# A change to a kernel

A Trainium2 kernel in raw Bass for eight cores. Each change is traced through the code before it is run; then its result is given, and at the end why.

## The inputs

From the reference program:

~~~python
D_MODEL = 1024
BATCH = 8
SEQ = 4096
DEPTH = 1
N_META = 16
BLOCK = 128
WINDOW = 128
HEAD_DIM = 64
A_HEADS = D_MODEL // 256
A_V_DIM = 2 * HEAD_DIM
A_WIDTH = A_HEADS * A_V_DIM
B_HEADS = D_MODEL // 128
B_KV_HEADS = max(1, B_HEADS // 4)
B_GROUP = B_HEADS // B_KV_HEADS
B_WIDTH = B_HEADS * HEAD_DIM
D_FF = -(-8 * D_MODEL // (3 * 256)) * 256
EPS = 1e-6
QA_W = A_HEADS * 2 * HEAD_DIM
KA_W = A_HEADS * 2 * HEAD_DIM
VA_W = A_WIDTH
QB_W = B_WIDTH
KB_W = B_KV_HEADS * HEAD_DIM
VB_W = B_KV_HEADS * HEAD_DIM
GATE_W = D_MODEL
PROJ_W = QA_W + KA_W + VA_W + QB_W + KB_W + VB_W + 2 * GATE_W
def setup_inputs(seed: int = 0) -> dict:
    key = jax.random.key(seed)
    ks = jax.random.split(key, 20)
    def w(k, shape, fan_in):
        return jax.random.normal(k, shape, jnp.float32) * (fan_in ** -0.5)
    def gain(k, shape):
        return 1.0 + 0.02 * jax.random.normal(k, shape, jnp.float32)
    return {
        "x": jax.random.normal(ks[0], (BATCH, SEQ, D_MODEL), jnp.float32),
        "meta_tokens": jax.random.normal(ks[1], (N_META, D_MODEL), jnp.float32),
        "norm_mix": gain(ks[2], (DEPTH, D_MODEL)),
        "w_in": w(ks[3], (DEPTH, D_MODEL, PROJ_W), D_MODEL),
        "lambda_q1": 0.1 * jax.random.normal(ks[4], (DEPTH, HEAD_DIM), jnp.float32),
        "lambda_k1": 0.1 * jax.random.normal(ks[5], (DEPTH, HEAD_DIM), jnp.float32),
        "lambda_q2": 0.1 * jax.random.normal(ks[6], (DEPTH, HEAD_DIM), jnp.float32),
        "lambda_k2": 0.1 * jax.random.normal(ks[7], (DEPTH, HEAD_DIM), jnp.float32),
        "subln_gain": gain(ks[8], (DEPTH, A_V_DIM)),
        "sink_logits": 0.5 * jax.random.normal(ks[9], (DEPTH, B_HEADS), jnp.float32),
        "w_branch_a": w(ks[10], (DEPTH, A_WIDTH, D_MODEL), A_WIDTH),
        "w_branch_b": w(ks[11], (DEPTH, B_WIDTH, D_MODEL), B_WIDTH),
        "w_out": w(ks[12], (DEPTH, D_MODEL, D_MODEL), D_MODEL),
        "norm_ffn": gain(ks[13], (DEPTH, D_MODEL)),
        "w_ff_gate": w(ks[14], (DEPTH, D_MODEL, D_FF), D_MODEL),
        "w_ff_up": w(ks[15], (DEPTH, D_MODEL, D_FF), D_MODEL),
        "w_ff_down": w(ks[16], (DEPTH, D_FF, D_MODEL), D_FF),
        "norm_final": gain(ks[17], (D_MODEL,)),
    }
~~~

## The kernel

This version passes the check below. Parts that the changes do not touch are left out, as marked.

~~~python
import numpy as np
import ml_dtypes
import concourse.bass as bass
import concourse.mybir as mybir
from concourse.bass_utils import run_bass_kernel_spmd
F32 = mybir.dt.float32
BF16 = mybir.dt.bfloat16
AF = mybir.ActivationFunctionType
ALU = mybir.AluOpType
AX = mybir.AxisListType
D = 1024
SEQ = 4096
NMETA = 16
L = SEQ + NMETA
DFF = 2816
PROJ_W = 4352
EPS = 1e-6
LAMBDA_INIT = 0.8 - 0.6 * 1.0
SLOPE_A = [2.0 ** (-2.0 * (i + 1)) for i in range(4)]
SLOPE_B = [2.0 ** (-1.0 * (i + 1)) for i in range(8)]
NEG = -8.0 * 30000.0 * 16.0
THR = 60.0
HEADS = (3, 2, 1, 0)
NW = 9
UNITS = 42
SBUF_LO, SBUF_HI = 16512, 229344
class Arena:
    def __init__(self, nc, base, limit):
        self.nc = nc
        self.off = base
        self.limit = limit
        self.n = 0
    def alloc(self, name, shape, dt):
        nbytes = int(np.prod(shape[1:])) * (2 if dt == BF16 else 4)
        o = (self.off + 63) // 64 * 64
        assert o + nbytes <= self.limit, (name, o, nbytes, self.limit)
        self.off = o + nbytes
        self.n += 1
        return self.nc.alloc_sbuf_tensor_at(f"{name}_{self.n}", list(shape), dt, offset=o)
def make_consts():
    kl = np.arange(128, dtype=np.float64)[:, None]
    cst = np.zeros((128, 288), np.float64)
# ... lines 43 to 63 left out
def first_order():
    jobs, order = [], []
    def job(kind, t, i, on):
        jobs.append(dict(j=len(jobs), kind=kind, t=t, i=i, on=on))
        order.append(("job", jobs[-1]))
# ... lines 69 to 93 left out
    count = {"a": 0, "v": 0}
# ... lines 95 to 101 left out
    for T in range(8):
# ... lines 103 to 130 left out
def kv_range(T, h):
    slope = SLOPE_A[h]
    blocks = ([j for j in range(0, 4 * T) if slope * (128.0 * (4 * T - j - 1) + 1.0) < THR] + list(range(4 * T, 4 * T + 4))
              + [j for j in range(4 * T + 4, 32) if slope * (128.0 * (j - 4 * T - 4) + 1.0) < THR])
    return min(blocks), max(blocks) + 1
# ... lines 136 to 145 left out
        for br in range(2):
            yield "Y", T, f, br
    for blk in range(4):
        for half in range(2):
# ... lines 150 to 159 left out
    for half in range(2):
        for blk in range(4):
            for k in range(6):
                yield "dn", T, half, blk, k
def ring_job(step):
    k = step[0]
    if k == "G":
        return step[:4], step[4] == 0, step[4] == 1
    if k == "W":
        return step[:4], step[4] == 0, step[4] == 1
    if k == "gu":
        return step[:4], step[4] == 0, step[4] == 1
    if k == "dn":
        return step[:4], step[4] == 0, step[4] == 5
    if k in ("Y", "tr", "yt", "bt"):
        return step, True, True
    return None, False, False
class Order:
    def __init__(self, tiles):
        self.tiles = tiles
        self.steps = []
        self.at = dict(pe=0.0, act=0.0, dve=0.0, pool=0.0)
        self.ready = {("q", 0): 20.0}
        self.bank = [0.0, 0.0]
        self.jobs = 0
        self.of = {}
        self.later = []
        self.done = set()
    def run(self, engine, need, cost):
        t = max([self.at[engine]] + [self.ready.get(n, 0.0) for n in need]) + cost
        self.at[engine] = t
        return t
    def claim(self, name):
        self.of[name] = self.jobs % 2
        self.jobs += 1
    def emit(self, st):
        self.steps.append(st)
        self.done.add(st if st[0] not in "sv" else (st[0], st[1]["n"]))
        k, rd = st[0], self.ready
        if k == "s":
            it = st[1]
            n = it["n"]
            rd["s"] = self.run("pe", [("half", n - 1)], 0.84 if it.get("ty", -1) >= 0 else 0.41) + 0.15
            for half in range(2):
                if it["bias"]:
                    rd["b"] = self.run("dve", ["s"], 0.7) + 0.1
                rd["p", n] = self.run("act", ["b" if it["bias"] else "s", ("pv", n - 2)], 0.6) + 0.12
                if half == 0:
                    rd["half", n] = rd["p", n]
        elif k == "v":
            it = st[1]
            n = it["n"]
            rd["pv", n] = self.run("pe", [("p", n)] + ([("g", it["grp"] - 1)] if it["first"] else []), 0.455) + 0.15
            if it["last"] and it["br"] == "A":
                rd["g", it["grp"]] = self.run("dve", [("pv", n)] + (["accfree"] if it["first_group"] else []),
                                              1.4 if it["gname"] == "diag" else 1.85) + 0.1
                if it["last_group"]:
                    self.later += [("fin", it["T"], it["h"], kk) for kk in range(5)] + [("yt", it["T"], it["h"])]
            elif it["last"]:
                rd["g", it["grp"]] = rd["bt", it["i"]] = self.run("dve", [("pv", n)], 1.4) + 0.1
                self.later.append(("bt", it["T"], it["i"]))
# ... lines 221 to 285 left out
        k, rd = st[0], self.ready
# ... lines 287 to 312 left out
    def needs(self, st):
        k = st[0]
        if k == "yt":
            return [("yt", st[1], st[2])]
        if k == "bt":
            return [("bt", st[2])]
        if k == "Y":
            return [("sg", st[1], st[2])]
        if k == "W":
            return [("m", st[1]), ("x", st[1], st[2])]
        if k == "tr":
            return [("hs", st[1], st[2])]
        if k == "gu" and st[2:] == (0, 0, 0):
            return [("mT", st[1])]
        if k == "dn" and st[2] == 0 and st[3] == 0:
            return [("hid", st[1])]
        return []
# ... lines 330 to 339 left out
            if it["tile_start"] and it["T"] == 1:
# ... lines 341 to 345 left out
        elif k in ("yt", "bt"):
# ... lines 347 to 355 left out
        elif k == "tr":
            return ("rs", st[1], st[2]) in done
        elif k == "sq":
            return st[1] == 0 or ("fsq", st[1] - 1, 3) in done
        elif k == "rs":
            m = st[1] * 4 + st[2]
            return m < 2 or ("tr", (m - 2) // 4, (m - 2) % 4) in done
        return True
    def when(self, st):
        k, rd = st[0], self.ready
        if k == "s":
            it = st[1]
            need = [("half", it["n"] - 1)] + ([("q", it["T"])] if it["tile_start"] else [])
        elif k == "v":
            it = st[1]
            need = [("p", it["n"])] + ([("g", it["grp"] - 1)] if it["first"] else [])
        elif k == "fin":
            need = [(None, ("rr", st[1], st[2]), None, ("sq", st[1], st[2]), ("ss", st[1], st[2]))[st[3]]]
        elif k == "sq":
            need = [("W", st[1], st[2])]
        elif k == "fsq":
            need = [("dn", st[1], st[2])]
        elif k in ("rs", "fo", "lx"):
            need = [st]
        else:
            name, first, last = ring_job(st)
            need = self.needs(st)
            if first:
                rd["bank"] = self.bank[self.jobs % 2]
                need = need + ["bank"]
        return max([0.0] + [rd.get(n, 0.0) for n in need])
    def build(self):
        att = []
        items = [it for tile in self.tiles for it in tile]
        for it in items:
            att.append(("s", it))
            if it["n"] > 0:
                att.append(("v", items[it["n"] - 1]))
        att.append(("v", items[-1]))
        fill = [st for T in range(-1, 8) for st in fill_steps(T)]
        weight = [0.0]
        for k, it in att:
# ... lines 398 to 400 left out
        for i, (k, it) in enumerate(att):
            T = it["T"]
# ... lines 403 to 405 left out
        for T in range(-1, 8):
# ... lines 407 to 460 left out
    jobs = {}
# ... lines 462 to 484 left out
def build_nc():
    nc = bass.Bass("TRN2", target_bir_lowering=False)
    def din(name, shape, dt=F32):
        return nc.dram_tensor(name, list(shape), dt, kind="ExternalInput").ap()
# ... lines 489 to 507 left out
    out = nc.dram_tensor("out", [SEQ, D], F32, kind="ExternalOutput").ap()
    w_scr = nc.dram_tensor("w_scr", [UNITS, 128, 2048], BF16, kind="Internal").ap()
    k_scr = nc.dram_tensor("k_scr", [4, 128, 4096], BF16, kind="Internal").ap()
    v_scr = nc.dram_tensor("v_scr", [4, 128, 32, 129], BF16, kind="Internal").ap()
    qa_scr = nc.dram_tensor("qa_scr", [8, 128, 4, 512], BF16, kind="Internal").ap()
    qb_scr = nc.dram_tensor("qb_scr", [8, 128, 4, 512], BF16, kind="Internal").ap()
    g_scr = nc.dram_tensor("g_scr", [64, 128, 2, 512], F32, kind="Internal").ap()
    PSF = nc.alloc_psum_tensor("psf", [128, 8 * 512], F32)
    PS3 = PSF.ap().rearrange("p (b n) -> p b n", n=512)
    def bank(i):
        return PS3[:, i, :]
    def bankb(i):
        return PSF.ap()[:, i * 512:(i + 1) * 512].bitcast(BF16)
    A = Arena(nc, SBUF_LO, SBUF_HI)
    ident = A.alloc("ident", [128, 128], BF16)
    cst = A.alloc("cst", [128, 288], F32)
# ... lines 524 to 538 left out
    KV_K = [A.alloc("kvk", [128, 4096], BF16) for _ in range(2)]
    KV_V = [A.alloc("kvv", [128, 32, 129], BF16) for _ in range(2)]
# ... lines 541 to 543 left out
    Pt = [A.alloc("Pt", [128, 2, 512], BF16) for _ in range(2)]
    wtab = A.alloc("wtab", [128, 896], F32)
    bwt = A.alloc("bwt", [128, 3, 2, 512], BF16)
# ... lines 547 to 570 left out
    G = Arena(nc, area_g, SBUF_HI)
# ... lines 572 to 575 left out
    B = Arena(nc, area_g, SBUF_HI)
# ... lines 577 to 588 left out
    H = Arena(nc, hid_at, B.off)
# ... lines 590 to 592 left out
    QT = [QT0, QT1]
# ... lines 594 to 596 left out
    def sem(name):
        return nc.alloc_semaphore(name)
# ... lines 599 to 605 left out
    t_first, a_first, v_first = sem("t_first"), sem("a_first"), sem("v_first")
    d_kst, d_vst, d_qst, d_scr = sem("d_kst"), sem("d_vst"), [sem("d_qst0"), sem("d_qst1")], [sem(f"d_scr{i}") for i in range(4)]
    d_tab, d_q, d_kv = sem("d_tab"), [sem("d_q0"), sem("d_q1")], [sem("d_kv0"), sem("d_kv1")]
    t_s, v_b, a_p, t_pv, v_g = sem("t_s"), sem("v_b"), sem("a_p"), sem("t_pv"), sem("v_g")
    v_y = sem("v_y")
    t_job, a_free, v_free = sem("t_job"), sem("a_free"), sem("v_free")
# ... lines 612 to 615 left out
    jobs1, order1, count1 = first_order()
    NJ1 = len(jobs1)
    tiles = attention_items()
    steps = Order(tiles).build()
    ring, ring_no = ring_tables(steps)
    NCONST = 9
    GLAST = ring["G", 7, 7, 1]["j"]
    first_b = min(it["grp"] for it in tiles[0] if it["br"] == "B")
    def block_rows(kb):
        return 16 if kb == 0 else 128
    def oreg(s, qb):
        ri = qb * 2 + s
        return 3 + ri // 3, (ri % 3) * 129, ri
    def sbank(n, half):
        return (2 * n + half) % 3
    def rbank(name):
        return 6 + ring[name]["j"] % 2
    def freed(name):
        return ring[name]["free"][1]
    def gate_slot(T, f):
        if f in (0, 7):
            return 0, 2 * T + (1 if f == 0 else 2)
        return f, T + 1
    def unit(T, kind, *a):
        if kind == "Y":
            f, br = a
            return T * UNITS + (f // 4) * 2 + br
        if kind == "W":
            half, part = a
            return T * UNITS + 4 + half * 2 + part
        if kind == "gu":
            f, sel = a
            return T * UNITS + 8 + f // 2 * 2 + sel
        half, k = a
        return T * UNITS + 30 + half * 6 + k
    def scr_group(u):
        return 0 if u < 8 else 1 if u < 18 else 2 if u < 30 else 3
    SCR_ALL = (8, 10, 12, 12)
    def units_done(st):
        if st[0] == "Y" and st[2] in (3, 7):
            return [unit(st[1], "Y", st[2], st[3])]
        if st[0] == "W" and st[2] == 3 and st[4] == 1:
            return [unit(st[1], "W", st[3], 0), unit(st[1], "W", st[3], 1)]
        if st[0] == "gu" and st[2] % 2 == 1 and st[4] == 1:
            return [unit(st[1], "gu", st[2], st[3])]
        if st[0] == "dn" and st[3] == 3:
            return [unit(st[1], "dn", st[2], st[4])]
        return []
    def program_tensor(pe):
        pe.wait_ge(d_id, 32)
        seen = set()
        for what, arg in order1:
# ... lines 668 to 695 left out
            if jb["j"] >= 6:
                back = jobs1[jb["j"] - 6]
                if back["on"] == "a":
                    pe.wait_ge(a_first, back["done"])
                else:
                    pe.wait_ge(v_first, back["done"])
            for c in range(8):
                if kind == "K":
# ... lines 704 to 724 left out
                    ins = pe.matmul(bank(b)[:16, 0:128], lhsT=Zm[:, c, :], rhs=Wkvb[:, c, 128:256],
                                    start=(c == 0), stop=(c == 7))
                elif kind == "Q":
                    ins = pe.matmul(bank(b), lhsT=Wq[:, c, i * 128:(i + 1) * 128], rhs=Zt[t][:, c, :],
                                    start=(c == 0), stop=(c == 7))
                else:
                    ins = pe.matmul(bank(b), lhsT=Wqb[:, c, i * 128:(i + 1) * 128], rhs=Zt[t][:, c, :],
                                    start=(c == 0), stop=(c == 7))
            ins.then_inc(t_first, 1)
        pe.wait_ge(d_wg, 64)
        def claim(name):
            j = ring[name]["j"]
            if j >= 2:
                on, count = ring_no[j - 2]["free"]
                if on == "a":
                    pe.wait_ge(a_free, count)
                else:
                    pe.wait_ge(v_free, count)
        def weights(u):
            pe.wait_ge(d_w[u % NW], 16 * (u // NW + 1))
            return Wr[u % NW]
        for st in steps:
            k = st[0]
            if k == "s":
                it = st[1]
                n, T, rows, blk = it["n"], it["T"], it["rows"], it["blk"]
                if n == 0:
                    pe.wait_ge(a_first, count1["a"])
                    pe.wait_ge(v_first, count1["v"])
                if it["br"] == "B" and it["grp"] == first_b:
                    pe.wait_ge(d_tab, 32)
                if it["tile_start"]:
                    pe.wait_ge(d_q[T % 2], 32 * (T // 2 + 1))
                if it["head_start"]:
                    pe.wait_ge(d_kv[it["kv"] % 2], 32 * (it["kv"] // 2 + 1))
                if n > 0:
                    pe.wait_ge(a_p, 2 * n - 1)
                if it["br"] == "A":
                    kt = Kmeta[:, it["h"], :] if blk < 0 else KV_K[it["kv"] % 2][:, blk * 128:(blk + 1) * 128]
                    for s in range(2):
                        ins = pe.matmul(PS3[:rows, sbank(n, s), :], lhsT=kt[s * 64:(s + 1) * 64, :],
                                        rhs=QT[T % 2][s * 64:(s + 1) * 64, it["h"], :], start=True, stop=True)
                else:
                    c0 = 0 if blk < 0 else 16 + 128 * blk
                    q0 = (it["i"] % 4) * 128
                    if blk >= 0:
                        for g in range(2):
                            pe.matmul(PS3[:, sbank(n, g), :], lhsT=ident[:, :], rhs=bwt[:, it["ty"], g, :],
                                      start=True, stop=False, skip_group_check=True)
                    for g in range(2):
                        ins = pe.matmul(PS3[:rows, sbank(n, g), :].rearrange("p (r q) -> p r q", q=128),
                                        lhsT=KTb[g * 64:(g + 1) * 64, c0:c0 + rows],
                                        rhs=QTb[T % 2][g * 64:(g + 1) * 64, :, q0:q0 + 128], start=(blk < 0), stop=True,
                                        skip_group_check=True)
                ins.then_inc(t_s, 1)
            elif k == "v":
                it = st[1]
                n, rows, blk = it["n"], it["rows"], it["blk"]
                pe.wait_ge(a_p, 2 * n + 2)
                if it["first"] and it["grp"] > 0:
                    pe.wait_ge(v_g, it["grp"])
                if it["br"] == "A":
                    va = Vmeta[:rows, it["h"], :] if blk < 0 else KV_V[it["kv"] % 2][:, blk, :]
                    for qb in range(4):
                        for s in range(2):
                            ob, oo, ri = oreg(s, qb)
                            ins = pe.matmul(PS3[:, ob, oo:oo + 129], lhsT=Pt[n % 2][:rows, s, qb * 128:(qb + 1) * 128],
                                            rhs=va, start=(it["first"] and ri % 3 == 0), stop=it["last"],
                                            skip_group_check=True)
                else:
                    for g in range(2):
                        for r in range(4):
                            ins = pe.matmul(PS3[:, 3 + g, r * 65:(r + 1) * 65],
                                            lhsT=Pt[n % 2][:rows, g, r * 128:(r + 1) * 128], rhs=Vb[:rows, blk + 1, g, :],
                                            start=(it["first"] and r == 0), stop=it["last"], skip_group_check=True)
                ins.then_inc(t_pv, 1)
            elif k == "yt":
                T, h = st[1:]
                claim(st)
                pe.wait_ge(v_y, T * 4 + HEADS.index(h) + 1)
                for qb in range(4):
                    ins = pe.transpose(out=bankb(rbank(st))[:, qb * 128:(qb + 1) * 128], in_=ybf4[:, qb, :],
                                       identity=ident[:, :])
                ins.then_inc(t_job, 1)
            elif k == "bt":
# ... lines 810 to 888 left out
    def program_scalar(act):
        def square_in(kb):
            rows = block_rows(kb)
            act.wait_ge(d_xt[kb % 4], 16 * (kb // 4 + 1))
            if kb > 0:
                act.wait_ge(a_sq, kb)
            act.activation(out=junk[:rows, :], in_=xt[kb % 4][:rows, :], func=AF.Square, scale=1.0 / 32.0,
                           accum_out=stt[:rows, kb % 4, 0:1]).then_inc(a_sq, 1)
        square_in(0)
        square_in(1)
        for what, arg in order1:
            if what == "turn":
                if arg + 2 < 33:
                    square_in(arg + 2)
                if arg == 20:
                    act.wait_ge(d_const, 16 * NCONST)
                    act.activation(out=esink[:], in_=esink[:], func=AF.Exp).then_inc(a_lam, 1)
                    act.wait_ge(v_lam, 2)
                    act.activation(out=lams[:, 2:4], in_=lams[:, 0:2], func=AF.Exp).then_inc(a_lam, 1)
                continue
            jb = arg
# ... lines 910 to 913 left out
            if kind == "Q":
                if i == 0 and t > 0:
                    act.wait_ge(d_qst[0], 16 * t)
                act.activation(out=qst[0][:, i, :], in_=bank(b), func=AF.Copy).then_inc(a_first, 1)
            elif kind == "QB":
                if i == 0 and t > 0:
                    act.wait_ge(d_qst[1], 16 * t)
                act.activation(out=qst[1][:, i, :], in_=bank(b), func=AF.Copy).then_inc(a_first, 1)
            elif kind == "VB":
                act.activation(out=Vb[:, 1 + 4 * t + i, :, 0:64], in_=bank(b)[:, 0:128].rearrange("p (g d) -> p g d", d=64),
                               func=AF.Copy).then_inc(a_first, 1)
            elif kind == "Km":
                act.activation(out=Kmeta[:, i, :], in_=bank(b)[:, 0:16], func=AF.Copy).then_inc(a_first, 1)
            else:
                act.activation(out=KTb[:, 0:16], in_=bank(b)[:, 0:16], func=AF.Copy).then_inc(a_first, 1)
        for st in steps:
            k = st[0]
            if k == "s":
                it = st[1]
                n, rows, T, blk = it["n"], it["rows"], it["T"], it["blk"]
                if n >= 2:
                    act.wait_ge(t_pv, n - 1)
                for half in range(2):
                    if it["bias"]:
                        act.wait_ge(v_b, 2 * it["nb"] + half + 1)
                    elif half == 0:
                        act.wait_ge(t_s, n + 1)
                    if it["br"] == "A" and it["gname"] != "diag":
                        h = it["h"]
                        col = h * 32 + (4 * T - blk) if it["gname"] == "below" else 128 + h * 32 + (blk - 4 * T - 4)
                        act.activation(out=Pt[n % 2][:, half, :], in_=PS3[:, sbank(n, half), :], func=AF.Exp, scale=0.125,
                                       bias=cst[:, col:col + 1]).then_inc(a_p, 1)
                    else:
                        act.activation(out=Pt[n % 2][:rows, half, :], in_=PS3[:rows, sbank(n, half), :], func=AF.Exp,
                                       scale=0.125).then_inc(a_p, 1)
            elif k == "G" and st[4] == 1:
                t, f, br, part = st[1:]
                q = t * 8 + f
                act.wait_ge(t_job, ring[st[:4]]["j"] + 1)
                g = 2 * q + br
                if g >= 4:
                    act.wait_ge(d_gst[g % 4], 16 * (g // 4))
                act.activation(out=gst[g % 4][:, :], in_=bank(rbank(st[:4])), func=AF.Tanh, scale=0.5).then_inc(a_free, 1)
            elif k == "sq":
                T, blk = st[1:]
                m = T * 4 + blk
                act.wait_ge(v_free, freed(("W", T, blk, 1)))
# ... lines 961 to 967 left out
            elif k == "gu" and st[3] == 0 and st[4] == 1:
                T, f = st[1:3]
                act.wait_ge(t_job, ring[st[:4]]["j"] + 1)
                if T * 22 + f >= 2:
                    pT, pf = divmod(T * 22 + f - 2, 22)
                    act.wait_ge(v_free, freed(("gu", pT, pf, 1)))
                act.activation(out=tg[f % 2][:, :], in_=bank(rbank(st[:4])), func=AF.Tanh, scale=0.5).then_inc(a_tg, 1)
            elif k == "fsq":
                T, blk = st[1:]
# ... lines 977 to 983 left out
    def program_vector(ve):
        nch = [0]
        def chain(ins):
            ins.then_inc(v_chain, 1)
            nch[0] += 1
        ve.wait_ge(d_id, 32)
        def norm_in(kb):
            rows = block_rows(kb)
            ve.wait_ge(p_rs, kb + 1)
            if kb >= 2:
                ve.wait_ge(t_tr, kb - 1)
            ve.tensor_scalar(out=xs[kb % 2][:rows, :], in0=xt[kb % 4][:rows, :], scalar1=stt[:rows, 4 + kb % 4, 0:1],
                             scalar2=None, op0=ALU.mult).then_inc(v_xs, 1)
        norm_in(0)
        ve.wait_ge(p_ones, 3)
        for what, arg in order1:
            if what == "turn":
# ... lines 1001 to 1007 left out
                ve.tensor_tensor(out=zt, in0=pv[:, :, 0:rows],
                                 in1=gmix[:, :].unsqueeze(2).broadcast_to([128, 8, rows]), op=ALU.mult).then_inc(v_zh, 1)
                if kb == 20:
                    ve.wait_ge(d_const, 16 * NCONST)
# ... lines 1012 to 1015 left out
                    for i in range(2):
                        ve.wait_ge(v_chain, 2 + i)
                        ve.tensor_reduce(out=lams[:, i:i + 1], in_=lamj[:, i, :], axis=AX.X, op=ALU.add).then_inc(v_lam, 1)
                    ve.wait_ge(a_lam, 2)
                    chain(ve.tensor_tensor(out=lams[:, 5:6], in0=lams[:, 3:4], in1=lams[:, 2:3], op=ALU.subtract))
# ... lines 1021 to 1028 left out
            if kind == "K":
                if i == 0 and t > 0:
                    ve.wait_ge(d_kst, 16 * t)
                ve.tensor_copy(out=kst[:, i, :], in_=bank(b)).then_inc(v_first, 1)
            elif kind == "KB":
                ve.tensor_copy(out=KTb[:, 16 + 512 * t:16 + 512 * (t + 1)], in_=bank(b)).then_inc(v_first, 1)
            elif kind == "V":
                if i == 0 and t > 0:
                    ve.wait_ge(d_vst, 16 * t)
                ve.tensor_copy(out=vst[:, :, i, 0:128], in_=bank(b).rearrange("p (h n) -> p h n", n=128)).then_inc(v_first, 1)
            elif kind == "Vm":
                ve.tensor_copy(out=Vmeta[:16, :, 0:128],
                               in_=bank(b)[:16, :].rearrange("p (h n) -> p h n", n=128)).then_inc(v_first, 1)
            else:
                ve.tensor_copy(out=Vb[:16, 0, :, 0:64],
                               in_=bank(b)[:16, 0:128].rearrange("p (g d) -> p g d", d=64)).then_inc(v_first, 1)
        ve.wait_ge(d_tab, 32)
        flat = acc[:].rearrange("p r c -> p (r c)")
        for st in steps:
            k = st[0]
            if k == "s" and st[1]["bias"]:
                it = st[1]
                ve.wait_ge(t_s, it["n"] + 1)
                for s in range(2):
                    sb = PS3[:, sbank(it["n"], s), :]
                    off = 384 - 128 * (it["blk"] - 4 * it["T"])
                    ve.scalar_tensor_tensor(out=sb, in0=wtab[:, off:off + 512], scalar=-8.0 * SLOPE_A[it["h"]],
                                            in1=sb, op0=ALU.mult, op1=ALU.add).then_inc(v_b, 1)
            elif k == "v" and st[1]["last"] and st[1]["br"] == "A":
                it = st[1]
                gname, h = it["gname"], it["h"]
                ve.wait_ge(t_pv, it["n"] + 1)
                if it["grp"] > 0:
                    ve.wait_ge(v_g, it["grp"])
                hn = it["T"] * 4 + HEADS.index(h)
                if it["first_group"] and hn > 0:
                    ve.wait_ge(p_acc, hn)
                    ve.wait_ge(v_rr, hn)
                if gname == "diag":
                    pieces = [(3, 0, 0, 387, 0), (4, 0, 3, 387, 0), (5, 0, 6, 258, 0)]
                else:
                    pieces = [(3, 0, 0, 258, 0), (3, 258, 2, 129, 1), (4, 0, 3, 129, 1), (4, 129, 4, 258, 2), (5, 0, 6, 258, 3)]
                base = 256 if gname == "below" else 272
                for ob, oo, ri, w, qb in pieces:
                    cap = cst[:, base + h * 4 + qb:base + h * 4 + qb + 1]
                    src = PS3[:, ob, oo:oo + w]
                    dst = flat[:, ri * 129:ri * 129 + w]
                    if it["first_group"] and gname == "diag":
                        ins = ve.tensor_copy(out=dst, in_=src)
                    elif it["first_group"]:
                        ins = ve.tensor_scalar(out=dst, in0=src, scalar1=cap, scalar2=None, op0=ALU.mult)
                    elif gname == "diag":
                        ins = ve.tensor_tensor(out=dst, in0=src, in1=dst, op=ALU.add)
                    else:
                        ins = ve.scalar_tensor_tensor(out=dst, in0=src, scalar=cap, in1=dst, op0=ALU.mult, op1=ALU.add)
                ins.then_inc(v_g, 1)
            elif k == "v" and st[1]["last"]:
                it = st[1]
                i = it["i"]
                ve.wait_ge(t_pv, it["n"] + 1)
                ov = PS3[:, 3:5, 0:260].rearrange("p g (r e) -> p g r e", e=65)
                chain(ve.tensor_tensor(out=d8[:, 0, :].rearrange("p (g r) -> p g r", g=2), in0=ov[:, :, :, 64],
                                       in1=esink[:, :].rearrange("p (g r) -> p g r", g=2), op=ALU.add))
                ve.wait_ge(v_chain, nch[0])
                chain(ve.reciprocal(out=d8[:, 1, :], in_=d8[:, 0, :]))
                ve.wait_ge(v_chain, nch[0])
                if i >= 2:
                    ve.wait_ge(t_job, ring["bt", (i - 2) // 4, i - 2]["j"] + 1)
                for g in range(2):
                    ins = ve.tensor_tensor(out=ybb[i % 2][:, g * 256:(g + 1) * 256].rearrange("p (r d) -> p r d", d=64),
                                           in0=ov[:, g, :, 0:64],
                                           in1=d8[:, 1, g * 4:(g + 1) * 4].unsqueeze(2).broadcast_to([128, 4, 64]), op=ALU.mult)
                ins.then_inc(v_g, 1)
            elif k == "fin":
                T, h, kk = st[1:]
                hn = T * 4 + HEADS.index(h)
                if kk == 0:
# ... lines 1106 to 1110 left out
                    ve.wait_ge(v_chain, nch[0])
                    ve.tensor_scalar(out=rn4[:, :], in0=rr8[:, :, 1], scalar1=neglam, scalar2=None, op0=ALU.mult).then_inc(v_rr, 1)
                elif kk == 3:
                    ve.wait_ge(p_sq, hn + 1)
                    ve.tensor_reduce(out=ss4[:, 0, :], in_=t4[:, :, :], axis=AX.X, op=ALU.add).then_inc(v_ss, 1)
                elif kk == 4:
                    ve.wait_ge(p_ss, hn + 1)
                    if hn > 0:
                        ve.wait_ge(t_job, ring["yt", (hn - 1) // 4, HEADS[(hn - 1) % 4]]["j"] + 1)
                    for qb in range(4):
                        ins = ve.scalar_tensor_tensor(out=ybf4[:, qb, :], in0=yv4[:, qb, :], scalar=ss4[:, 1, qb:qb + 1],
                                                      in1=subln[:, :], op0=ALU.mult, op1=ALU.mult)
                    ins.then_inc(v_y, 1)
            elif k == "yt":
                T, h = st[1:]
                ve.wait_ge(t_job, ring[st]["j"] + 1)
                if T > 0:
                    ve.wait_ge(t_job, ring["Y", T - 1, 7, 1]["j"] + 1)
                ve.tensor_copy(out=yT[:, h, :], in_=bankb(rbank(st))[:, 0:512]).then_inc(v_free, 1)
            elif k == "bt":
                T, i = st[1:]
                ve.wait_ge(t_job, ring[st]["j"] + 1)
                ve.tensor_copy(out=yT[:, 4:8, (i % 4) * 128:(i % 4 + 1) * 128],
                               in_=bankb(rbank(st))[:, 0:512].rearrange("p (c t) -> p c t", t=128)).then_inc(v_free, 1)
            elif k == "Y":
                T, f, br = st[1:]
                slot, use = gate_slot(T, f)
                ve.wait_ge(t_job, ring[st]["j"] + 1)
                if br == 0:
                    ve.wait_ge(d_sg[slot], 16 * use)
                ve.scalar_tensor_tensor(out=sgG[slot][:, br, :], in0=sgG[slot][:, br, :], scalar=1.0, in1=bank(rbank(st)),
                                        op0=ALU.add, op1=ALU.mult).then_inc(v_free, 1)
            elif k == "W" and st[4] == 1:
                T, blk, half = st[1:4]
                ve.wait_ge(t_job, ring[st[:4]]["j"] + 1)
                ve.wait_ge(d_x[blk], 16 * (T + 1))
                ve.scalar_tensor_tensor(out=h1[:, blk, half * 512:(half + 1) * 512], in0=bank(rbank(st[:4])), scalar=0.5,
                                        in1=h1[:, blk, half * 512:(half + 1) * 512], op0=ALU.mult, op1=ALU.add).then_inc(v_free, 1)
            elif k == "rs":
                T, blk = st[1:]
                m = T * 4 + blk
                ve.wait_ge(p_rs2, m + 1)
                if m >= 2:
                    ve.wait_ge(t_job, ring["tr", (m - 2) // 4, (m - 2) % 4]["j"] + 1)
                ve.tensor_scalar(out=hsb[blk % 2][:, :], in0=h1[:, blk, :], scalar1=stt[:, blk, 2:3], scalar2=None,
                                 op0=ALU.mult).then_inc(v_hs, 1)
            elif k == "tr":
                T, blk = st[1:]
                pv = bankb(rbank(st)).rearrange("p (c t) -> p c t", t=128)
                ve.wait_ge(t_job, ring[st]["j"] + 1)
                ve.tensor_tensor(out=mT[:, :, blk * 128:(blk + 1) * 128], in0=pv[:, :, :],
                                 in1=gffn[:, :].unsqueeze(2).broadcast_to([128, 8, 128]), op=ALU.mult).then_inc(v_free, 1)
            elif k == "gu" and st[3] == 1 and st[4] == 1:
                T, f = st[1:3]
                gate, up = ("gu", T, f, 0), ("gu", T, f, 1)
                ve.wait_ge(a_tg, T * 22 + f + 1)
                ve.scalar_tensor_tensor(out=tg[f % 2][:, :], in0=tg[f % 2][:, :], scalar=1.0, in1=bank(rbank(gate)),
                                        op0=ALU.add, op1=ALU.mult).then_inc(v_free, 1)
                ve.wait_ge(t_job, ring[up]["j"] + 1)
                ve.wait_ge(v_free, freed(gate))
                ve.tensor_tensor(out=hidT[:, f, :], in0=tg[f % 2][:, :], in1=bank(rbank(up)), op=ALU.mult).then_inc(v_free, 1)
            elif k == "dn" and st[4] == 5:
                T, half, blk = st[1:4]
                ve.wait_ge(t_job, ring[st[:4]]["j"] + 1)
                ve.scalar_tensor_tensor(out=h1[:, blk, half * 512:(half + 1) * 512], in0=bank(rbank(st[:4])), scalar=0.5,
                                        in1=h1[:, blk, half * 512:(half + 1) * 512], op0=ALU.mult, op1=ALU.add).then_inc(v_free, 1)
            elif k == "fo":
                T, blk = st[1:]
                ve.wait_ge(p_rsf, T * 4 + blk + 1)
                ve.scalar_tensor_tensor(out=h1[:, blk, :], in0=h1[:, blk, :], scalar=stt[:, 4 + blk, 2:3], in1=gfin[:, :],
                                        op0=ALU.mult, op1=ALU.mult).then_inc(v_o, 1)
    def program_gpsimd(po):
        nch = [0]
        def root(dst, src, eps):
            po.tensor_scalar(out=src, in0=src, scalar1=eps, scalar2=None, op0=ALU.add).then_inc(p_chain, 1)
            nch[0] += 1
            po.wait_ge(p_chain, nch[0])
            return po.tensor_tensor(out=dst, in0=src, in1=mhalf[:src.shape[0], 0:src.shape[1]], op=ALU.pow)
# ... lines 1189 to 1206 left out
        def load_wg(j):
            po.dma_start(out=Wg[:, :, j * 512:(j + 1) * 512],
                         in_=w_in[:, 2304 + j * 512:2304 + (j + 1) * 512].rearrange("(c p) n -> p c n", p=128)).then_inc(d_wg, 16)
# ... lines 1210 to 1233 left out
        for kb in range(33):
            rows = block_rows(kb)
            po.wait_ge(a_sq, kb + 1)
            root(stt[:rows, 4 + kb % 4, 0:1], stt[:rows, kb % 4, 0:1], EPS).then_inc(p_rs, 1)
            if 2 <= kb < 6:
                load_weights(kb - 2)
# ... lines 1240 to 1243 left out
        def load_q(T):
            po.dma_start(out=QT[T % 2][:], in_=qa_scr[T]).then_inc(d_q[T % 2], 16)
            po.dma_start(out=QTb[T % 2][:], in_=qb_scr[T]).then_inc(d_q[T % 2], 16)
        def load_kv(kv):
            T, h = kv // 4, HEADS[kv % 4]
            b0, b1 = kv_range(T, h)
            po.dma_start(out=KV_K[kv % 2][:, b0 * 128:b1 * 128], in_=k_scr[h][:, b0 * 128:b1 * 128]).then_inc(d_kv[kv % 2], 16)
            po.dma_start(out=KV_V[kv % 2][:, b0:b1, :], in_=v_scr[h][:, b0:b1, :]).then_inc(d_kv[kv % 2], 16)
        po.wait_ge(t_first, NJ1)
        po.wait_ge(a_first, count1["a"])
        po.wait_ge(v_first, count1["v"])
        po.wait_ge(v_zh, 33)
        po.wait_ge(d_kst, 128)
# ... lines 1257 to 1262 left out
        for st in steps:
# ... lines 1264 to 1272 left out
            elif k == "G" and st[3:] == (1, 1):
                if st[1:3] == (0, 7):
                    po.wait_ge(t_job, ring[st[:4]]["j"] + 1)
                    load_q(1)
                if st[2] % 2 == 1 and st[1] > 0 and 7 + st[1] * 4 + st[2] // 2 < 30:
                    cast_unit(7 + st[1] * 4 + st[2] // 2)
            elif k == "fin" and st[3] == 1:
# ... lines 1280 to 1283 left out
                po.tensor_tensor(out=yv4[:, :, :], in0=accv[:, :, 0, 0:128],
                                 in1=rr8[:, :, 0].unsqueeze(2).broadcast_to([128, 4, 128]), op=ALU.mult).then_inc(p_chain, 1)
                nch[0] += 1
                po.tensor_tensor(out=t4[:, :, :], in0=accv[:, :, 1, 0:128],
                                 in1=rn4[:, :].unsqueeze(2).broadcast_to([128, 4, 128]), op=ALU.mult).then_inc(p_acc, 1)
            elif k == "fin" and st[3] == 2:
                hn = st[1] * 4 + HEADS.index(st[2])
                po.wait_ge(p_chain, nch[0])
                po.wait_ge(p_acc, hn + 1)
                po.tensor_tensor(out=yv4[:, :, :], in0=yv4[:, :, :], in1=t4[:, :, :], op=ALU.add).then_inc(p_chain, 1)
                nch[0] += 1
                po.wait_ge(p_chain, nch[0])
                po.tensor_tensor(out=t4[:, :, :], in0=yv4[:, :, :], in1=yv4[:, :, :], op=ALU.mult).then_inc(p_sq, 1)
            elif k == "fin" and st[3] == 3:
                hn = st[1] * 4 + HEADS.index(st[2])
# ... lines 1299 to 1310 left out
            elif k == "Y" and st[3] == 1:
# ... lines 1312 to 1315 left out
                po.wait_ge(v_free, freed(st))
                po.tensor_tensor(out=mT[:, f, :], in0=sgG[slot][:, 0, :], in1=sgG[slot][:, 1, :], op=ALU.add).then_inc(p_m, 1)
    def program_sync(sp):
        def load_block(kb):
            if kb >= 4:
                sp.wait_ge(v_xs, kb - 3)
            sp.dma_start(out=xt[kb % 4][:, :], in_=x[(kb - 1) * 128:kb * 128, :]).then_inc(d_xt[kb % 4], 16)
        sp.dma_start(out=xt[0][:16, :], in_=meta).then_inc(d_xt[0], 16)
        load_block(1)
        sp.dma_start(out=ident[:], in_=ident_d).then_inc(d_id, 16)
        load_block(2)
        sp.dma_start(out=gmix[:], in_=n_mix.rearrange("(c p) -> p c", p=128), allow_slow_non_contiguous=True).then_inc(d_id, 16)
        load_block(3)
        load_block(4)
        def load_consts():
            sp.dma_start(out=cst[:], in_=cst_d).then_inc(d_const, 16)
            sp.dma_start(out=gffn[:], in_=n_ffn.rearrange("(c p) -> p c", p=128), allow_slow_non_contiguous=True).then_inc(d_const, 16)
            sp.dma_start(out=gfin[:], in_=n_fin.partition_broadcast(128)).then_inc(d_const, 16)
            sp.dma_start(out=subln[:], in_=subln_d.partition_broadcast(128)).then_inc(d_const, 16)
            sp.dma_start(out=esink[:], in_=sink_d.partition_broadcast(128)).then_inc(d_const, 16)
            for i in range(4):
                sp.dma_start(out=lamt[:, i, :], in_=lam_in[i].partition_broadcast(128)).then_inc(d_const, 16)
        for what, arg in order1:
# ... lines 1339 to 1346 left out
            if kind == "K" and i == 3:
                sp.wait_ge(v_first, jb["done"])
                sp.dma_start(out=k_scr[:, :, 512 * t:512 * (t + 1)].rearrange("h p n -> p h n"), in_=kst[:]).then_inc(d_kst, 16)
            elif kind == "V" and i == 3:
                sp.wait_ge(v_first, jb["done"])
                sp.dma_start(out=v_scr[:, :, 4 * t:4 * t + 4, :].rearrange("h p k n -> p h k n"), in_=vst[:]).then_inc(d_vst, 16)
            elif kind == "Q" and i == 3:
# ... lines 1354 to 1368 left out
        def load_unit(u):
            w = u % UNITS
            n = 1024 if w in (35, 41) else 2048
            if u < UNITS:
                sp.wait_ge(d_scr[scr_group(u)], 16 * SCR_ALL[scr_group(u)])
            sp.dma_start(out=Wr[u % NW][:, 0:n], in_=w_scr[w][:, 0:n]).then_inc(d_w[u % NW], 16)
        def load_gates(T, f):
            slot = gate_slot(T, f)[0]
            sp.dma_start(out=sgG[slot][:], in_=g_scr[T * 8 + f]).then_inc(d_sg[slot], 16)
        def load_x(T, blk):
            m = T * 4 + blk
            sp.dma_start(out=h1[:, blk, :], in_=x[128 * m:128 * (m + 1), :]).then_inc(d_x[blk], 16)
        nu = 0
        for st in steps:
# ... lines 1383 to 1408 left out
            elif k == "Y" and st[2:] == (1, 1):
                T = st[1]
                sp.wait_ge(p_m, 8 * T + 1)
                load_gates(T, 7)
            elif k == "W" and st[2:] == (0, 1, 1) and st[1] < 7:
                T = st[1]
# ... lines 1415 to 1438 left out
        for blk in range(4):
# ... lines 1440 to 1450 left out
    cst, wt, bw, ident = make_consts()
# ... lines 1452 to 1467 left out
~~~

## The check

Each version is built for the chip and then run in the instruction-level simulator with its race detector on. The run must end, and the outputs must be finite and agree with the reference within bounds. A version can fail by a data race, a semaphore race, a deadlock, NaN or inf, wrong values, a read of memory that it has not written, or a refusal by the build. The simulator fills memory that was never written with NaN and refuses most reads of bytes that still belong to an earlier tile. The race detector takes semaphore waits and drains, with what follows from them, as order. Queue order serves between TensorE's matmuls and transposes, except in the row-tile case below; on another engine it does not order a compute instruction's write after an earlier compute instruction's read, whatever the distance. It also counts as data races, when nothing orders them, two engines on one PSUM bank and 32-partition quadrant, reads included; two matmuls from different row tiles of one tiling mode into one bank and quadrant; and two Pool instructions in which different Q7 cores both read or both write the same 16 partitions, the cores being counted from each operand's start partition. A wait on an engine's compute instruction covers its earlier compute instructions. Most reads of SBUF or PSUM bytes last written under another tensor's name are refused, padding included.

## Change 1, to the kernel above

~~~diff
--- before.py
+++ after.py
@@ -180,7 +180,7 @@
         self.steps = []
         self.at = dict(pe=0.0, act=0.0, dve=0.0, pool=0.0)
         self.ready = {("q", 0): 20.0}
-        self.bank = [0.0, 0.0]
+        self.bank = [0.0, 0.0, 0.0]
         self.jobs = 0
         self.of = {}
         self.later = []
@@ -190,7 +190,7 @@
         self.at[engine] = t
         return t
     def claim(self, name):
-        self.of[name] = self.jobs % 2
+        self.of[name] = self.jobs % 3
         self.jobs += 1
     def emit(self, st):
         self.steps.append(st)
@@ -199,13 +199,10 @@
         if k == "s":
             it = st[1]
             n = it["n"]
-            rd["s"] = self.run("pe", [("half", n - 1)], 0.84 if it.get("ty", -1) >= 0 else 0.41) + 0.15
-            for half in range(2):
-                if it["bias"]:
-                    rd["b"] = self.run("dve", ["s"], 0.7) + 0.1
-                rd["p", n] = self.run("act", ["b" if it["bias"] else "s", ("pv", n - 2)], 0.6) + 0.12
-                if half == 0:
-                    rd["half", n] = rd["p", n]
+            rd["s"] = self.run("pe", [("p", n - 1)], 0.84 if it.get("ty", -1) >= 0 else 0.41) + 0.15
+            if it["bias"]:
+                rd["b"] = self.run("dve", ["s"], 1.4) + 0.1
+            rd["p", n] = self.run("act", ["b" if it["bias"] else "s", ("pv", n - 2)], 1.07) + 0.12
         elif k == "v":
             it = st[1]
             n = it["n"]
@@ -365,7 +362,7 @@
         k, rd = st[0], self.ready
         if k == "s":
             it = st[1]
-            need = [("half", it["n"] - 1)] + ([("q", it["T"])] if it["tile_start"] else [])
+            need = [("p", it["n"] - 1)] + ([("q", it["T"])] if it["tile_start"] else [])
         elif k == "v":
             it = st[1]
             need = [("p", it["n"])] + ([("g", it["grp"] - 1)] if it["first"] else [])
@@ -381,7 +378,7 @@
             name, first, last = ring_job(st)
             need = self.needs(st)
             if first:
-                rd["bank"] = self.bank[self.jobs % 2]
+                rd["bank"] = self.bank[self.jobs % 3]
                 need = need + ["bank"]
         return max([0.0] + [rd.get(n, 0.0) for n in need])
     def build(self):
@@ -625,11 +622,9 @@
         return 16 if kb == 0 else 128
     def oreg(s, qb):
         ri = qb * 2 + s
-        return 3 + ri // 3, (ri % 3) * 129, ri
-    def sbank(n, half):
-        return (2 * n + half) % 3
+        return 2 + ri // 3, (ri % 3) * 129, ri
     def rbank(name):
-        return 6 + ring[name]["j"] % 2
+        return 5 + ring[name]["j"] % 3
     def freed(name):
         return ring[name]["free"][1]
     def gate_slot(T, f):
@@ -734,8 +729,11 @@
         pe.wait_ge(d_wg, 64)
         def claim(name):
             j = ring[name]["j"]
-            if j >= 2:
-                on, count = ring_no[j - 2]["free"]
+            if j == 0:
+                pe.wait_ge(a_first, count1["a"])
+                pe.wait_ge(v_first, count1["v"])
+            if j >= 3:
+                on, count = ring_no[j - 3]["free"]
                 if on == "a":
                     pe.wait_ge(a_free, count)
                 else:
@@ -758,21 +756,21 @@
                 if it["head_start"]:
                     pe.wait_ge(d_kv[it["kv"] % 2], 32 * (it["kv"] // 2 + 1))
                 if n > 0:
-                    pe.wait_ge(a_p, 2 * n - 1)
+                    pe.wait_ge(a_p, n)
                 if it["br"] == "A":
                     kt = Kmeta[:, it["h"], :] if blk < 0 else KV_K[it["kv"] % 2][:, blk * 128:(blk + 1) * 128]
                     for s in range(2):
-                        ins = pe.matmul(PS3[:rows, sbank(n, s), :], lhsT=kt[s * 64:(s + 1) * 64, :],
+                        ins = pe.matmul(PS3[:rows, s, :], lhsT=kt[s * 64:(s + 1) * 64, :],
                                         rhs=QT[T % 2][s * 64:(s + 1) * 64, it["h"], :], start=True, stop=True)
                 else:
                     c0 = 0 if blk < 0 else 16 + 128 * blk
                     q0 = (it["i"] % 4) * 128
                     if blk >= 0:
                         for g in range(2):
-                            pe.matmul(PS3[:, sbank(n, g), :], lhsT=ident[:, :], rhs=bwt[:, it["ty"], g, :],
+                            pe.matmul(PS3[:, g, :], lhsT=ident[:, :], rhs=bwt[:, it["ty"], g, :],
                                       start=True, stop=False, skip_group_check=True)
                     for g in range(2):
-                        ins = pe.matmul(PS3[:rows, sbank(n, g), :].rearrange("p (r q) -> p r q", q=128),
+                        ins = pe.matmul(PS3[:rows, g, :].rearrange("p (r q) -> p r q", q=128),
                                         lhsT=KTb[g * 64:(g + 1) * 64, c0:c0 + rows],
                                         rhs=QTb[T % 2][g * 64:(g + 1) * 64, :, q0:q0 + 128], start=(blk < 0), stop=True,
                                         skip_group_check=True)
@@ -780,7 +778,7 @@
             elif k == "v":
                 it = st[1]
                 n, rows, blk = it["n"], it["rows"], it["blk"]
-                pe.wait_ge(a_p, 2 * n + 2)
+                pe.wait_ge(a_p, n + 1)
                 if it["first"] and it["grp"] > 0:
                     pe.wait_ge(v_g, it["grp"])
                 if it["br"] == "A":
@@ -794,7 +792,7 @@
                 else:
                     for g in range(2):
                         for r in range(4):
-                            ins = pe.matmul(PS3[:, 3 + g, r * 65:(r + 1) * 65],
+                            ins = pe.matmul(PS3[:, 2 + g, r * 65:(r + 1) * 65],
                                             lhsT=Pt[n % 2][:rows, g, r * 128:(r + 1) * 128], rhs=Vb[:rows, blk + 1, g, :],
                                             start=(it["first"] and r == 0), stop=it["last"], skip_group_check=True)
                 ins.then_inc(t_pv, 1)
@@ -933,19 +931,18 @@
                 n, rows, T, blk = it["n"], it["rows"], it["T"], it["blk"]
                 if n >= 2:
                     act.wait_ge(t_pv, n - 1)
-                for half in range(2):
-                    if it["bias"]:
-                        act.wait_ge(v_b, 2 * it["nb"] + half + 1)
-                    elif half == 0:
-                        act.wait_ge(t_s, n + 1)
-                    if it["br"] == "A" and it["gname"] != "diag":
-                        h = it["h"]
-                        col = h * 32 + (4 * T - blk) if it["gname"] == "below" else 128 + h * 32 + (blk - 4 * T - 4)
-                        act.activation(out=Pt[n % 2][:, half, :], in_=PS3[:, sbank(n, half), :], func=AF.Exp, scale=0.125,
-                                       bias=cst[:, col:col + 1]).then_inc(a_p, 1)
-                    else:
-                        act.activation(out=Pt[n % 2][:rows, half, :], in_=PS3[:rows, sbank(n, half), :], func=AF.Exp,
-                                       scale=0.125).then_inc(a_p, 1)
+                if it["bias"]:
+                    act.wait_ge(v_b, it["nb"] + 1)
+                else:
+                    act.wait_ge(t_s, n + 1)
+                if it["br"] == "A" and it["gname"] != "diag":
+                    h = it["h"]
+                    col = h * 32 + (4 * T - blk) if it["gname"] == "below" else 128 + h * 32 + (blk - 4 * T - 4)
+                    act.activation(out=Pt[n % 2][:, :, :], in_=PS3[:, 0:2, :], func=AF.Exp, scale=0.125,
+                                   bias=cst[:, col:col + 1]).then_inc(a_p, 1)
+                else:
+                    act.activation(out=Pt[n % 2][:rows, :, :], in_=PS3[:rows, 0:2, :], func=AF.Exp,
+                                   scale=0.125).then_inc(a_p, 1)
             elif k == "G" and st[4] == 1:
                 t, f, br, part = st[1:]
                 q = t * 8 + f
@@ -1049,11 +1046,10 @@
             if k == "s" and st[1]["bias"]:
                 it = st[1]
                 ve.wait_ge(t_s, it["n"] + 1)
-                for s in range(2):
-                    sb = PS3[:, sbank(it["n"], s), :]
-                    off = 384 - 128 * (it["blk"] - 4 * it["T"])
-                    ve.scalar_tensor_tensor(out=sb, in0=wtab[:, off:off + 512], scalar=-8.0 * SLOPE_A[it["h"]],
-                                            in1=sb, op0=ALU.mult, op1=ALU.add).then_inc(v_b, 1)
+                off = 384 - 128 * (it["blk"] - 4 * it["T"])
+                ve.scalar_tensor_tensor(out=PS3[:, 0:2, :], in0=wtab[:, off:off + 512].unsqueeze(1).broadcast_to([128, 2, 512]),
+                                        scalar=-8.0 * SLOPE_A[it["h"]], in1=PS3[:, 0:2, :], op0=ALU.mult,
+                                        op1=ALU.add).then_inc(v_b, 1)
             elif k == "v" and st[1]["last"] and st[1]["br"] == "A":
                 it = st[1]
                 gname, h = it["gname"], it["h"]
@@ -1065,9 +1061,9 @@
                     ve.wait_ge(p_acc, hn)
                     ve.wait_ge(v_rr, hn)
                 if gname == "diag":
-                    pieces = [(3, 0, 0, 387, 0), (4, 0, 3, 387, 0), (5, 0, 6, 258, 0)]
+                    pieces = [(2, 0, 0, 387, 0), (3, 0, 3, 387, 0), (4, 0, 6, 258, 0)]
                 else:
-                    pieces = [(3, 0, 0, 258, 0), (3, 258, 2, 129, 1), (4, 0, 3, 129, 1), (4, 129, 4, 258, 2), (5, 0, 6, 258, 3)]
+                    pieces = [(2, 0, 0, 258, 0), (2, 258, 2, 129, 1), (3, 0, 3, 129, 1), (3, 129, 4, 258, 2), (4, 0, 6, 258, 3)]
                 base = 256 if gname == "below" else 272
                 for ob, oo, ri, w, qb in pieces:
                     cap = cst[:, base + h * 4 + qb:base + h * 4 + qb + 1]
@@ -1086,7 +1082,7 @@
                 it = st[1]
                 i = it["i"]
                 ve.wait_ge(t_pv, it["n"] + 1)
-                ov = PS3[:, 3:5, 0:260].rearrange("p g (r e) -> p g r e", e=65)
+                ov = PS3[:, 2:4, 0:260].rearrange("p g (r e) -> p g r e", e=65)
                 chain(ve.tensor_tensor(out=d8[:, 0, :].rearrange("p (g r) -> p g r", g=2), in0=ov[:, :, :, 64],
                                        in1=esink[:, :].rearrange("p (g r) -> p g r", g=2), op=ALU.add))
                 ve.wait_ge(v_chain, nch[0])
~~~

### Trace

1. The hunks in order.
 - `Order.bank` gets three entries, and `claim` uses `jobs % 3`.
 - `emit` and `when` model one exp and one bias op per item. The key `"half"` becomes `"p"`.
 - `oreg`: accumulators move from banks 3-5 to 2-4. `sbank` is removed, so scores sit in banks 0 and 1. `rbank`: ring banks go from 6-7 to 5-7.
 - PE `claim`: waits on job j-3, plus first-phase waits at j == 0.
 - PE scores and PV: `a_p` thresholds are n and n+1, banks 0/1, B accumulators `2 + g`.
 - ScalarE: one exp per item over `PS3[:, 0:2, :]`, with one `a_p` increment.
 - VectorE: one bias op over both banks with one `v_b` increment, pieces moved down one bank, `ov = PS3[:, 2:4, ...]`.

2. Bank partition. `oreg` has ri = 0..7, so banks 2 + 0..2 = 2, 3, 4. The largest offset is 2*129 + 129 = 387 columns, below 512. The pieces read 2 (ri 0-2), 3 (ri 3-5) and 4 (ri 6-7), which agrees: ri 3 at (3, 0), ri 4 at (3, 129), ri 6 at (4, 0) with width 258. B writes 2 and 3 with 4*65 = 260 columns, and `ov` reads 2:4 over 0:260. Ring jobs land in 5, 6, 7 and scores in 0, 1. The three sets are disjoint, eight banks in all.

3. `a_p` counts. Each item increments once, so after item n the value is n+1. Order on PE is s0, s1, v0, s2, v1. s1 waits `a_p >= 1` (exp 0 finished with banks 0/1). v0 waits 1. s2 waits 2 and v1 waits 2. A middle trip, n = 100: s100 waits 100, meaning exp 99 is done, and its scores then overwrite banks 0/1. The last v waits for its own exp. Does the overwrite also come after the bias op of item n-1? Exp n-1 waits on `v_b` first, so the order follows through ScalarE.

4. Pt slots. Exp n writes `Pt[n % 2]` after `t_pv >= n - 1`, which means PV of n-2 has read that slot. For n = 2 the wait is 1, satisfied by v0, and v0 precedes s3 on PE. Exp 2 needs `t_s` 3, s2 needs `a_p` 2, and exp 1 needs only `t_s` 2, or `v_b`. No cycle appears.

5. `v_b` counts. Old values were `2*nb + half + 1` with two increments; the new ones are `nb + 1` with one. The first biased item has nb = 0 if the old count is right (wait 1 for half 0 in the passing code), so the new wait is 1. It is met by the single `.then_inc(v_b, 1)`, which covers both banks. For an unbiased item the wait is `t_s >= n+1`, taken after both score matmuls.

6. The fused bias op. Is a [128, 2, 512] operand legal? in0 is an SBUF slice with a zero step in the middle dimension; in1 and out are the same two PSUM banks in fp32. VectorE may take only one tensor input from PSUM, as the Trainium skill states, and here only in1 comes from PSUM. Offsets are 384, 256, 128, 0 for blk - 4T = 0..3, so the slice ends at 896 at most, the width of `wtab`. Each element is read and rewritten at the same address, and the op writes fp32, a 4-byte dtype, as the Trainium skill asks of VectorE writes to PSUM.

7. The fused exp. The input is 1024 fp32 columns over two banks and the output is `Pt[n % 2][:, :, :]`, shape [128, 2, 512]. The Trainium skill states that one instruction may read several PSUM banks, and 1024 is under the ScalarE PSUM limit of 4K. For meta items the `else` branch takes `[:rows, 0:2, :]`, the 16 rows that PE wrote; for other A groups all 128 rows are read, the same extent as the two removed halves.

8. Row tiles. In A, s = 0 uses partitions 0-63 and s = 1 uses 64-127 of the array. Do they meet in one bank? s picks bank 0 or 1, so never within an item, and across items the `a_p` wait separates them. B's K halves likewise go to bank g. The identity matmul into each bank uses all 128 rows with start=True, and the K half after it accumulates in queue order. The zero region of each start is its own bank.

9. Accumulator flags. For A, `start` holds at ri 0, 3, 6, the first matmul issued in banks 2, 3, 4, since the qb/s loop runs ri in order. For B, r == 0 starts bank 2 + g. A group's first PV waits `v_g >= grp`, which VectorE raises after its last read of the previous group.

10. Handover from the first phase. Bank 5 is now a ring bank, and first-phase jobs rotate over six banks whose mapping is in unprinted lines. Ring job 0 now waits `a_first` and `v_first` at their full counts. PE reaches this after issuing all first jobs, and ScalarE and VectorE reach those counts from first-phase work alone, so the wait ends. It covers those engines' earlier instructions. Jobs 1 and 2 follow on the same PE queue. Bank 2 for accumulators and 0/1 for scores are covered by the same waits at n == 0.

11. Ring reuse. Job j writes bank 5 + j % 3 after the free of j-3, the previous user of that bank; j = 3 waits on job 0, j = 4 on job 1. Could removing the j-2 wait expose another buffer? `tg` is protected by `freed(("gu", pT, pf, 1))`, `ybf4` by the t_job of the last yt, `ybb` by the bt of i-2, `hsb` by the tr of m-2, and `yT` by the Y job of T-1. For `hidT`, VectorE passes dn of T-1 with its `t_job` wait before later gu writes. None of these stands on the ring depth.

12. Deadlock through the ring. A gate bank is freed only at the `up` step. Under the old depth, even one foreign job between gate and up would have made up wait on its own gate; the new depth needs two. The insertion rule is in unprinted parts of `build` and `may`, and the printed change only loosens the wait. Unprinted `emit` lines use `self.of`; with three entries, index 2 is in range.

13. Step order changes with the cost model. Printed waits name items or jobs by table lookups from the same `steps`, so they follow the new order. The model key `"p"` for n-1 = -1 is absent and reads as 0.0 through `rd.get`. Unprinted gpsimd and sync lines cannot be checked for a use of `a_p` or `v_b`; no printed wait still has the old scale.

14. Weighing. The riskiest new access is the ring's use of bank 5, closed by `pe.wait_ge(v_first, count1["v"])` and its `a_first` twin at j == 0; next are banks 0/1, closed by `pe.wait_ge(a_p, n)`. No fault follows from the printed lines. The remaining risk is an unprinted use of an old count and the altered schedule. A pass is expected.

Verdict before the run: it passes the check (chance of passing: 84 in 100).

### Result

The version passed the check. It also gave the right result on a Trainium2 chip.

## Why change 1 passed

A near version failed with a data race:

~~~text
PsumBankConflict: PSUM bank conflict (core 0): Activation READ(psf) and the earlier PE WRITE(psf) both use PSUM bank 5, partitions 0-31, and nothing orders them: the earlier instruction is PE instruction #1672 and engine Activation is only synchronized with PE instructions through #1656.
Prior Instruction I-2057 :  PE Matmult out=[dt.float32@psf_set+2560:[[4096, 128], [1, 512]]] in=[dt.bfloat16@Zt_201_97_set+3584:[[4096, 128], [1, 512]], dt.bfloat16@Wg_209_105_set+14336:[[16384, 128], [1, 128]]] start_tensor_calc=False stop_tensor_calc=True tile_size=(128, 128) tile_position=(0, 0)  update:S[t_job]++1
[cut]
~~~

From that version to this one:

~~~diff
--- before.py
+++ after.py
@@ -730,4 +730,7 @@
         def claim(name):
             j = ring[name]["j"]
+            if j == 0:
+                pe.wait_ge(a_first, count1["a"])
+                pe.wait_ge(v_first, count1["v"])
             if j >= 3:
                 on, count = ring_no[j - 3]["free"]
~~~

The most fragile point is the handover of PSUM bank 5. The kernel before the change put ring jobs in banks 6 and 7 (`return 6 + ring[name]["j"] % 2`). First-phase jobs wait on the job six back, and the score and accumulator banks 0-5 were guarded at `n == 0` by the full `a_first` and `v_first` counts. With `5 + ring[name]["j"] % 3`, ring job 0 takes bank 5, where ScalarE may still be reading first-phase results.

The near version lacked the `if j == 0:` waits. Its message shows this. PE #1672 writes `psf` at element 2560 = 5 × 512 and updates `t_job`, so it ends a ring job, likely job 0, from `Zt` and `Wg`. The Activation read has PE order only through #1656. A tanh evacuation waits on `t_job`, so the read is likely a first-phase copy, which the message does not name.

The deciding rule is the check's, repeated in the message: two engines on one bank and quadrant need an order. The Trainium skill likewise lists a TensorE write against a ScalarE read as a collision. `pe.wait_ge(a_first, count1["a"])` and the `v_first` wait supply that order. Jobs 1 and 2 follow on the same PE queue, and later jobs wait on the job three back.

The trace in hindsight. The forecast was right. Step 10 decided it: it named bank 5 as newly shared with the first phase and closed it with the two waits at `j == 0`, the lines the near version lacked. Steps 3 and 5 closed the new counts, and step 9 the moved accumulator banks, from printed lines. Step 10's first-phase bank mapping, step 12's insertion rule and step 13's gpsimd and sync lines rested on left-out code; the pass settles those doubts for this schedule in the simulator, and the chip run gave the right result.

To carry over. When a ring of PSUM banks grows into a bank that an earlier phase used, check that the first ring job waits for that phase's readers, since the wait on the job one ring-length back does not cover it.
